# A change to a kernel

A Trainium2 kernel in raw Bass. Each change is traced through the code before it is run; then its result is given, and at the end why.

## The inputs

From the reference program:

~~~python
D_MODEL = 1024
BATCH = 1
SEQ = 256
DEPTH = 2
HEAD_DIM = 64
RET_HEADS = 4
RET_DK = 64
RET_DV = 128
DIL_HEADS = 4
SB_HEADS = 4
MIX_WIDTH = RET_HEADS * RET_DV + DIL_HEADS * HEAD_DIM + SB_HEADS * HEAD_DIM
IN_SIZES = (RET_HEADS * RET_DK, RET_HEADS * RET_DK, RET_HEADS * RET_DV, RET_HEADS * RET_DV,
            DIL_HEADS * HEAD_DIM, DIL_HEADS * HEAD_DIM, DIL_HEADS * HEAD_DIM,
            SB_HEADS * HEAD_DIM, SB_HEADS * HEAD_DIM, SB_HEADS * HEAD_DIM)
IN_WIDTH = sum(IN_SIZES)
D_FF = 2816
BLOCK = 128
RET_CHUNK = 128
WINDOWS = (128, 512, 2048)
DILATIONS = (1, 4, 16)
ROPE_THETA = 10000.0
ALPHA = (2.0 * DEPTH) ** 0.25
BETA = (8.0 * DEPTH) ** -0.25
LN_EPS = 1e-5
GN_EPS = 1e-6
FFN_RES = 0.5
N_MOD = 9
GRID_W = 64
CTX_LEN = 256
N_Q_HEADS = 8
N_KV_HEADS = 2
ATTN_WIDTH = N_Q_HEADS * HEAD_DIM
KV_WIDTH = N_KV_HEADS * HEAD_DIM
Q_BLOCK = 128
POOL_WINDOWS = (2, 4, 8, 16)
N_POOL_GROUPS = 4
POOL_GROUP_DIM = 128
CONV_WIDTH = D_MODEL
CONV_K = 3
def setup_inputs(seed=0):
    out = dict(first_inputs(seed))
    for name, value in second_inputs(seed + 1).items():
        if name != "x":
            out[name + "_2"] = value
    return out
def setup_inputs(seed=0):
    import zlib
    import numpy as np
    out = dict(_drawn_inputs(seed))
    spreads = {}
    factors = {'b_ada': 5.326,
     'ctx_2': 8.0,
     'c_ctx_2': 5.193,
     'b_mod_2': 8.0,
     'q_norm_g_2': 8.0,
     'k_norm_g_2': 8.0,
     'pool_scale_2': 8.0}
    for name, (base, spread) in spreads.items():
        noise = np.random.default_rng([zlib.crc32(name.encode()), seed]).standard_normal(out[name].shape)
        drawn = base * np.exp(spread * noise) if base else spread * noise
        out[name] = __import__('jax').numpy.asarray(drawn.astype(out[name].dtype))
    for name, factor in factors.items():
        out[name] = (out[name] * factor).astype(out[name].dtype)
    return out
~~~

## The kernel

This version passes the check below. Parts that the changes do not touch are left out, as marked.

~~~python
from contextlib import ExitStack
import numpy as np
import concourse.bass as bass
from concourse import mybir
F32 = mybir.dt.float32
R32 = mybir.dt.float32r
ALU = mybir.AluOpType
ACT = mybir.ActivationFunctionType
AX_X = mybir.AxisListType.X
P = 128
S = 256
TT = S // P
D = 1024
KC = D // P
# ... lines 15 to 45 left out
SLOTS = 12
# ... lines 47 to 52 left out
    def at(self, name, inst=0):
        return inst * len(self.names) + self.names.index(name) + 1
    def sig(self, name):
        assert self.names[self.next] == name, (self.names[self.next], name)
        self.next = (self.next + 1) % len(self.names)
        return self.s
# ... lines 59 to 95 left out
    pool = np.zeros((4, S, S))
    for g, w in enumerate((2, 4, 8, 16)):
        for q in range(S):
            lo, hi = max(q - w // 2, 0), min(q + w // 2, S)
            pool[g, lo:hi, q] += 1.0 / (hi - lo)
            pool[g, q, q] -= 1.0
    out["pool"] = pool.reshape(4, TT, P, S).transpose(2, 0, 1, 3).astype(np.float32)
    return out
CONSTS = ("ident", "ones", "later", "strict", "decay", "windows", "closed", "rope1")
CONSTS2 = ("pool", "w_grp", "rope2", "qk_gain", "p_scale", "w_router", "conv_w", "slot_no")
def build(nc, A, out):
    with ExitStack() as ctx:
        def sb(name, shape):
            return ctx.enter_context(nc.sbuf_tensor(name, shape, F32))
        def sem(name):
            return ctx.enter_context(nc.semaphore(name))
        def steps(name, names):
            return Steps(sem(name), names)
        ds = bass.ds
# ... lines 115 to 122 stand in the diff
        scr = sb("scr", [P, SCR])
        W_mod = sb("W_mod", [P, 2, 2048])
        x_tok = sb("x_tok", [P, TT, D])
        uT = sb("uT", [P, KC, S])
        y_tok = tmp
        first_mod = [W_mod[:, 0, :], W_mod[:, 1, :]] + [W[:, s, :] for s in (6, 7, 3, 4, 5)] + [W_mod[:, 0, :]]
        gate_row = sb("gate_row", [P, D])
        gain_row = sb("gain_row", [P, D])
        att_0 = sb("att_0", [P, D])
        mod_acc = sb("mod_acc", [P, D])
        mod_bias = sb("mod_bias", [P, 256])
        mod_out = sb("mod_out", [P, 256])
        first_row = [mod_out, mod_acc[:, 0:256]]
        cond = sb("cond", [P, JOBS, KC])
        cond_now = sb("cond_now", [P, KC, 32])
        mix_bias = [mod_bias, cond_now[:, :, :].rearrange("p k n -> p (k n)")]
        mix_acc = [mod_acc, att_0, mod_acc, mod_acc, mod_acc]
        cvec = sb("cvec_sb", [P, 2, 3, KC])
        ctx_mod = cvec[:, 0, 0:2, :]
        shift_c = sb("shift_c", [P, KC])
        scale_c = sb("scale_c", [P, KC])
        u_scale = sb("u_scale", [P, KC])
        u_shift = sb("u_shift", [P, KC])
        gain_c = sb("gain_c", [P, KC])
        bias_c = sb("bias_c", [P, KC])
        inv = sb("inv", [P, TT])
        stats = sb("stats", [P, 8, 6])
        mv = sb("mv", [P, 8, 2])
        rstd = sb("rstd", [P, 8])
        neg_max = sb("neg_max", [P, 2, 4])
        den = sb("den", [P, 16])
        key_max = sb("key_max", [P, 16])
        K = {n: sb("k_" + n, list(A[n].shape)) for n in CONSTS}
        qm = sb("qm", [P, 12, S])
        psum = ctx.enter_context(nc.psum_tensor("psum", [P, 8, 512], F32))
        def part(of, at, *shape):
            n = int(np.prod(shape))
            v = of[:, at:at + n]
            names = "abcd"[:len(shape)]
            if len(shape) > 1:
                v = v.rearrange(f"p ({' '.join(names)}) -> p {' '.join(names)}", **dict(zip(names[:-1], shape)))
            return v
        def carve(at, *shape):
            assert at + int(np.prod(shape)) <= SCR, (at, shape)
            return part(scr, at, *shape)
        silu_g = part(att_0, 0, 2, S)
        h_now = part(att_0, 512, 2, S)
        gu_hi = part(parts, 0, 2, 2, KC, P)
        gu_lo = part(parts, 4096, 2, 2, KC, P)
        d_hi = part(parts, 8192, 2, D)
        d_lo = part(parts, 10240, 2, D)
        u_hi = part(parts, 12288, KC, S)
        u_lo = part(parts, 14336, KC, S)
        h_hi = part(parts, 16384, 2, S)
        h_lo = part(parts, 16896, 2, S)
        proj = carve(0, TT, IN_W)
        kT = carve(6144, 6, S)
        att = [part(att_0, 0, 2, 3 * P), y_tok[:, :, 0:3 * P]]
# ... lines 181 to 184 left out
        proj2 = carve(0, TT, MIX2_W)
        ctx_kv = carve(2560, TT, 256)
        kT2 = carve(3072, 512)
        prob = carve(3584, 2, 512)
        probT = carve(4608, 2, 512)
        ctx_uT = carve(5632, KC, S)
        squares = carve(5632, TT, 12 * HD)
        pooledT = part(att_0, 0, 4, S)
        ctx_tok = part(qm[:, 4:12, :].rearrange("p a b -> p (a b)"), 0, TT, D)
        wm0, wm1 = W_mod[:, 0, :], W_mod[:, 1, :]
        pool_c = part(wm0, 0, 4, TT, S)
        bias_late = wm0[:, 0:D]
        w_grp = part(wm1, 0, 4, P)
        rope2 = part(wm1, 512, 2, TT, 32)
        qk_gain = part(wm1, 640, 2, HD)
        p_scale = wm1[:, 768:772]
        routeT = part(wm1, 800, 2, 32)
        slot_no = wm1[:, 880:1008]
        route = part(wm1, 1024, 4, S)
        w_router = part(mod_acc, 0, LAYERS, KC * EXPERTS)
# ... lines 205 to 214 stand in the diff
        e_h = carve(4608, S)
        e_hT = carve(4864, 2, P)
        spare = [wm0, part(qm[:, :, :].rearrange("p a b -> p (a b)"), 0, 2048), tmp[:, :, :].rearrange("p a b -> p (a b)"),
                 uT[:, :, :].rearrange("p a b -> p (a b)")]
        R = carve(5120, D)
        G_now = carve(6144, TT, P)
        GT = carve(6400, S)
        sel = carve(6656, TT, EXPERTS * CAP)
        s_const = sem("constants_loaded")
        s_cvec = sem("conditions_loaded")
        pe_cols = sem("first_columns_in_psum")
        s_const2 = sem("constants2_loaded")
        s_x = sem("x_loaded")
        landed = [sem(f"landed{s}") for s in range(SLOTS)]
        spare_landed = [sem(f"spare_landed{s}") for s in range(SPARE)]
        first_landed = [sem(f"first_mod_landed{c}") for c in range(8)]
        mod_landed = [sem(f"mod_landed{s}") for s in range(2)]
        mod_freed = [sem(f"mod_freed{s}") for s in range(2)]
        bias_landed = sem("mod_bias_landed")
# ... lines 234 to 245 left out
        u_low = sem("uT_low")
# ... lines 247 to 262 left out
        pn_x = sem("x_tok_tiles")
        s_ctx = sem("ctx_loaded")
        ctx_cols = sem("ctx_shift_scale_landed")
        qm_clean = sem("qm_zeroed_again")
        tr_pe = sem("turned_banks")
        tr_act = sem("uT_half_act")
        tr_dve = sem("uT_half_dve")
        s_out = sem("out_stored")
        m_pe = steps("mixer_pe", "p30 p31 p40 p41 p50 qk2 p51 qk3 p00 qk4 qk5 A0 p01 A1 B0 p10 C0 A2 B1 p11 C1 A3 B2 p20 C2 "
                     "qk0 qk1 B3 A4 C3 A5 C4 C5 p21 out".split())
        m_act = steps("mixer_act", "ev30 ev31 ev40 ev41 ev50 qk2 ev51 ev00 qk4 exp0 ev01 ln1 PT0 ev10 exp2 a1 ev11 PT2 ln3 "
                      "ev20 qk0 a3 gn_sqrt ev21 silu_g".split())
        m_dve = steps("mixer_dve", "rot1 qk3 qk5 max0 p0 na1 rot0 lk1 max2 s1 y0 am1 p2 y1 na3 lk3 y2 qk1 s3 r4 am3 r5 y3 "
                      "gn_var y".split())
        m2_pe = steps("mix2_pe", "c0 c1 p00 p01 p10 p11 p02 p12 kT q pool0 pool1 S0 S1 grp0 grp1 T0 S2".split()
                      + sum([([f"T{n + 1}"] if n < 15 else []) + [f"V{n}"] + ([f"S{n + 3}"] if n < 13 else [])
                             for n in range(16)], [])
                      + ["yT0", "yT1", "out"])
        m2_act = steps("mix2_act", "c0 c1 p00 p01 p10 p11 rms p02 p12 kT q e0 e1 grp0 grp1 PT0".split()
# ... lines 282 to 290 stand in the diff
        e_pe = steps("expert_pe", [f"k{k}" for k in range(KC)] + ["gT", "hT"] + [f"d{q}" for q in range(4)] + ["out"])
        e_act = steps("expert_act", ["silu", "hT", "R"])
        e_dve = steps("expert_dve", ["xG", "h", "gT", "R"])
        FFN_TILES = 2 * LAYERS * TILES
        MIXIN_S, MIXOUT_S = (7, 0, 6, 1, 2), (3, 4, 5, 8)
        STEPS = 2 * PAIRS + 1
        LAYER_FILLS = [STEPS + 1] * 3 + [STEPS] * 3 + [3] + [2] * 5
        fills = [LAYERS * n for n in LAYER_FILLS]
        before = {}
        for phase, slots_, units in (("in", MIXIN_S, 1), ("out", MIXOUT_S, 1), ("moe0", range(SLOTS), 2 * EXPERTS),
                                     ("cin", range(SLOTS), 1), ("cout", range(4), 1),
                                     ("moe1", range(SLOTS), 2 * EXPERTS)):
            for s in slots_:
                before[phase, s] = fills[s]
                fills[s] += units - (2 if phase.startswith("moe") and s < SPARE else 0)
        def slot_landed(phase, s):
            return 16 * before[phase, s] + 16 * (2 if phase.startswith("moe") else 1)
        def expert_landed(layer, s, e, first):
            return e * 32 + (slot_landed(f"moe{layer}", s) - (32 if s < SPARE and not first else 0))
        block = ctx.enter_context(nc.Block())
        @block.sync
        def _(sp):
# ... lines 313 to 342 left out
            def step_weights(l, k, parity, j, used, between=lambda: None):
# ... lines 344 to 346 left out
                for n in range(2):
                    src = A[names[n]][ds(l, 1), :, ds(j * STEP, STEP)]
                    sp.dma_start(part(W[:, b + n, :], 0, KC, STEP), src.rearrange("a (k p) n -> p (a k) n", p=P)
                                 ).then_inc(landed[b + n], 16)
# ... lines 351 to 353 left out
                sp.dma_start(part(W[:, b + 2, :], 0, 2, D), src.rearrange("a (k p) n -> p (a k) n", p=P)
                             ).then_inc(landed[b + 2], 16)
# ... lines 356 to 370 left out
            for l in range(LAYERS):
# ... lines 372 to 375 left out
                for u in range(MIX_USES):
# ... lines 377 to 379 left out
                    if u < 2:
                        sp.wait_ge(pn_x, l * 6 + 2)
# ... lines 382 to 386 left out
                    if u < MIX_IN_USES:
                        g, half = MIX_GROUPS[u // 2], u % 2
                        src = A["w_in"][ds(l, 1), 512 * half:512 * half + 512, 512 * g:512 * g + 512]
                        dst = part(W[:, s, :], 0, 4, 512)
                    else:
                        r0 = 256 * (u - MIX_IN_USES)
                        src = A["w_out"][ds(l, 1), r0:r0 + 256, :]
                        dst = part(W[:, s, :], 0, 2, D)
                    sp.dma_start(dst, src.rearrange("a (k p) n -> p (a k) n", p=P)).then_inc(landed[s], 16)
                ffn_stream(l, 1)
            sp.wait_ge(m_pe.s, m_pe.at("out", LAYERS - 1))
            for g in (2, 0, 1, 3, 4):
# ... lines 399 to 402 left out
                sp.dma_start(part(W[:, s, :], 0, KC, 256),
                             A["w_mix_in"][:, 256 * g:256 * g + 256].rearrange("(k p) n -> p k n", p=P)
                             ).then_inc(landed[s], 16)
            def rows_of(w, s, g):
                sp.dma_start(part(W[:, s, :], 0, 2, D), w[256 * g:256 * g + 256, :].rearrange("(k p) n -> p k n", p=P)
                             ).then_inc(landed[s], 16)
# ... lines 409 to 412 left out
            def expert_slot(layer, e, s, into=None, done=None):
                if s < KC:
                    to = W[:, s, :] if into is None else into
                    for n, w in enumerate((A["w_exp_gate"], A["w_exp_up"])):
                        sp.dma_start(to[:, D * n:D * n + D], w[layer, ds(e, 1), P * s:P * s + P, :]
                                     .rearrange("a p n -> p (a n)")).then_inc(landed[s] if done is None else done, 16)
                else:
                    r0 = 256 * (s - KC)
                    sp.dma_start(part(W[:, s, :], 0, 2, D), A["w_exp_down"][layer, ds(e, 1), r0:r0 + 256, :]
                                 .rearrange("a (k p) n -> p (a k) n", p=P)).then_inc(landed[s], 32)
            def slot_use(s):
                return f"k{s}" if s < KC else f"d{s - KC}"
            def expert_stream(layer, first_wait):
# ... lines 426 to 429 left out
                for s in range(SPARE):
                    if s == 2:
                        sp.wait_ge(pn_x, 2 * (6 + 2 * layer) + 4)
# ... lines 433 to 449 left out
            for u in range(12):
                sp.wait_ge(e_pe.s, e_pe.at(slot_use(u), EXPERTS - 1))
                c0 = D * (u % 3) + 256 * (u // 3)
                sp.dma_start(part(W[:, u, :], 0, KC, 256), A["w_conv_in"][:, c0:c0 + 256]
                             .rearrange("(k p) n -> p k n", p=P)).then_inc(landed[u], 16)
            for s in range(4):
                sp.wait_ge(cv_pe.s, cv_pe.at(f"f{2 * (s // 3) + 1}"))
                rows_of(A["w_conv_out"], s, s)
            free = {s: (cv_pe.s, cv_pe.at(f"f{2 * (s // 3) + 1}")) for s in range(4, SLOTS)}
            free |= {s: (cv_pe.s, cv_pe.at("out")) for s in range(4)}
            expert_stream(1, free)
            for t in range(TT):
                sp.wait_ge(pn_x, 2 + 2 * 9 + t + 1)
# ... lines 463 to 465 left out
        def _(pool):
# ... lines 467 to 480 left out
            def gate(s, row, need=None):
                if need is not None:
                    pool.wait_ge(mod_stored, need)
                pool.wait_ge(pn_x, s * 2 + 2)
# ... lines 485 to 505 left out
            pool.memset(qm[:, 0:6, :], 0.0).then_inc(zeroed, 1)
            pool.memset(qm[:, 6:12, :], 0.0).then_inc(zeroed, 1)
# ... lines 508 to 528 left out
            pool.memset(qm[:, 4:8, :], 0.0).then_inc(qm_clean, 1)
# ... lines 530 to 541 left out
        def _(pe):
            ident = K["ident"]
            def mod_quarter(job, done, c, bank=6, first=None):
# ... lines 545 to 553 left out
                for kk in range(2):
                    for q in range(4):
                        ins = pe.matmul(psum[32 * q:32 * q + 32, bank, 0:256], cond_now[:, 2 * c + kk, :],
                                        part(w, 0, 2, D)[:, kk, 256 * q:256 * q + 256],
                                        start=(c == 0 and kk == 0), stop=(c == 3 and kk == 1), skip_group_check=True)
                ins.then_inc(mod_freed[c % 2], 1)
            def mod_sum(job, bank=6, acc=mod_acc):
                pe.wait_ge(mod_freed[1], job * 2 + 2)
                pe.wait_ge(mod_taken, job)
                for q in range(4):
                    ins = pe.matmul(psum[32 * q:32 * q + 32, bank, 0:256], K["ones"][:, 0:32], acc[:, 256 * q:256 * q + 256],
                                    start=True, stop=True, skip_group_check=True)
# ... lines 566 to 575 left out
            def turn_tile(ready, t):
                pe.wait_ge(pn_x, ready)
# ... lines 578 to 582 left out
            def turn_tiles(first):
                for t in range(TT):
                    turn_tile(first + t, t)
# ... lines 586 to 590 left out
            def ffn(l, k):
                f0 = 1 + l * (2 * TILES) + k * TILES
                def gate_up(t, i=0):
# ... lines 594 to 596 left out
                    for g in range(2):
                        for n, (w, u) in enumerate(((gu_hi, u_hi), (gu_lo, u_hi), (gu_hi, u_lo))):
                            if t == 0 and g == 0 and n == 2:
                                pe.wait_ge(u_low, l * 2 + (k + 1))
# ... lines 601 to 605 left out
                def down(t, i=0):
                    pe.wait_ge(lo_d, f0 + i * 4 + (t + 1))
                    pe.wait_ge(dve_h, f0 + i * 4 + (t + 1))
                    for tt in range(TT):
                        for n, (h_, w) in enumerate(((h_hi, d_hi), (h_hi, d_lo), (h_lo, d_hi))):
                            for h in range(2):
                                ins = pe.matmul(psum[:, 2 * tt + h, :], h_[:, t % 2, P * tt:P * tt + P],
                                                w[:, t % 2, 512 * h:512 * h + 512], start=(t == 0 and n == 0),
                                                stop=(t == TILES - 1 and n == 2), skip_group_check=True)
# ... lines 615 to 628 left out
            def times_rows(src, slots, between=lambda: None):
                at = []
                for tt in range(TT):
                    for kc in range(KC):
                        if tt == 0 and kc % 2 == 0:
                            at.append(slots(kc // 2))
                        w = part(W[:, at[kc // 2], :], 0, 2, D)
                        for h in range(2):
                            ins = pe.matmul(psum[:, 2 * tt + h, :], src[:, kc, P * tt:P * tt + P],
                                            w[:, kc % 2, 512 * h:512 * h + 512], start=(kc == 0), stop=(kc == KC - 1),
                                            skip_group_check=True)
# ... lines 640 to 643 left out
            def mixer(l):
                def slot(u):
                    s = MIX_S[u]
                    n = STEPS // 2 + 2 if s < 3 else MIX_S[:u + 1].count(s)
                    pe.wait_ge(landed[s], (l * LAYER_FILLS[s] + n) * 16)
                    return s
                def project(g, t, bank):
                    for kc in range(KC):
                        u = 2 * MIX_GROUPS.index(g) + kc // 4
                        s = slot(u) if kc % 4 == 0 else MIX_S[u]
                        ins = pe.matmul(psum[:, bank, :], uT[:, kc, P * t:P * t + P],
                                        part(W[:, s, :], 0, 4, 512)[:, kc % 4, :], start=(kc == 0), stop=(kc == KC - 1))
# ... lines 656 to 665 left out
                def scores(b):
                    kind, hb = ATT[b]
                    for hh in range(2):
                        q, k_ = qm[:, NH * kind + 2 * hb + hh, :], kT[:, 2 * kind + hb, :]
# ... lines 670 to 677 left out
                def second(b):
# ... lines 679 to 685 left out
                    else:
                        pe.wait_ge(m_dve.s, m_dve.at(f"lk{b}", l))
                        for hh in range(2):
                            lk = stb_z[:, hh, :]
                            pe.matmul(bk[:, hh, 0:3 * P], K["later"][:, :], lk, start=True, stop=False, skip_group_check=True)
                            ins = pe.matmul(bk[:, hh, P:S], K["ones"][:, :], lk[:, S:3 * P], start=False, stop=True,
                                            skip_group_check=True)
# ... lines 693 to 774 left out
                times_rows(uT, lambda u: slot(MIX_IN_USES + u), lambda: row_sum(4)).then_inc(m_pe.sig("out"), 1)
# ... lines 776 to 785 left out
            for l in range(LAYERS):
                turn_tiles(6 * l + 1)
                turned(l * 4)
                ffn(l, 0)
                turn_tiles(6 * l + 3)
                turned(l * 4 + 1)
                mixer(l)
                turn_tiles(6 * l + 5)
# ... lines 794 to 797 left out
            def in_slot(phase, s):
                pe.wait_ge(landed[s], slot_landed(phase, s))
                return s
            for t in range(TT):
                turn_tile(13 + t, t)
                s = in_slot("in", MIXIN_S[2]) if t == 0 else MIXIN_S[2]
                if t == 0:
                    pe.wait_ge(pn_var, 11)
                for kc in range(KC):
                    ins = pe.matmul(psum[:, t, 0:256], ctx_uT[:, kc, P * t:P * t + P], part(W[:, s, :], 0, KC, 256)[:, kc, :],
# ... lines 808 to 810 left out
            for t, b in ((0, 0), (0, 1), (1, 0), (1, 1), (0, 2), (1, 2)):
                if t == 0 and b < 2:
                    pe.wait_ge(m2_act.s, m2_act.at(f"c{b}"))
                for n, g in enumerate(((0, 1), (2,), (3, 4))[b]):
                    s = in_slot("in", MIXIN_S[g]) if t == 0 else MIXIN_S[g]
                    for kc in range(KC):
                        ins = pe.matmul(psum[:, 3 * t + b, 256 * n:256 * n + 256], uT[:, kc, P * t:P * t + P],
                                        part(W[:, s, :], 0, KC, 256)[:, kc, :], start=(kc == 0), stop=(kc == KC - 1))
# ... lines 819 to 838 left out
            def qk2(n):
                h, t = n // 2, n % 2
                pe.matmul(psum[:, 4 + n % 2, :], qm[:, 2 * (h % 4) + h // 4, P * t:P * t + P], kT2[:, :],
# ... lines 842 to 879 left out
            times_rows(uT, lambda u: in_slot("out", MIXOUT_S[u])).then_inc(m2_pe.sig("out"), 1)
            def experts(layer):
                for t in range(TT):
                    for kc in range(KC):
                        ins = pe.matmul(psum[:, 4, EXPERTS * t:EXPERTS * t + EXPERTS], uT[:, kc, P * t:P * t + P],
# ... lines 885 to 890 left out
                pe.wait_ge(r_dve.s, r_dve.at("slot", layer))
# ... lines 892 to 903 left out
                def expert(e, first, extra=False):
                    E = e + EXPERTS * layer
                    pe.wait_ge(e_dve.s, e_dve.at("xG", E))
                    for kc in range(KC):
# ... lines 908 to 910 left out
                        else:
                            pe.wait_ge(landed[kc], expert_landed(layer, kc, e, first))
                            w = part(W[:, kc, :], 0, 2, 4, 256)
                        for q in range(4):
                            ins = pe.matmul(psum[32 * q:32 * q + 32, 4, :].rearrange("p (g n) -> p g n", g=2),
                                            xe_now[:, kc, :], w[:, :, q, :], start=(kc == 0), stop=(kc == KC - 1),
                                            skip_group_check=True)
# ... lines 918 to 934 left out
                    for c in range(KC):
                        s = KC + c // 2
                        if c % 2 == 0:
                            pe.wait_ge(landed[s], expert_landed(layer, s, e, first))
                        for q in range(4):
                            ins = pe.matmul(psum[32 * q:32 * q + 32, 6, 0:256], e_hT[:, c % 2, 32 * (c // 2):32 * (c // 2) + 32],
                                            part(W[:, s, :], 0, 2, D)[:, c % 2, 256 * q:256 * q + 256],
                                            start=(c == 0), stop=(c == KC - 1), skip_group_check=True)
                        if c % 2:
                            ins.then_inc(e_pe.sig(f"d{c // 2}"), 1)
                    pe.wait_ge(e_act.s, e_act.at("R", E))
                    pe.wait_ge(e_dve.s, e_dve.at("R", E))
                    if first:
                        pe.wait_ge(r_act.s, r_act.at("s6", layer))
                        pe.wait_ge(r_dve.s, r_dve.at("s7", layer))
                    for tt in range(TT):
                        for h in range(2):
                            ins = pe.matmul(psum[:, 2 * tt + h, :], GT[:, P * tt:P * tt + P], R[:, 512 * h:512 * h + 512],
                                            start=first, stop=True, skip_group_check=True)
                    ins.then_inc(e_pe.sig("out"), 1)
                expert(0, True)
                expert(1, False, True)
                with pe.Fori(2, EXPERTS) as e:
                    expert(e, False)
            turn_tiles(15)
            turned(10)
            experts(0)
            turn_tiles(17)
            turned(11)
# ... lines 964 to 977 stand in the diff
            turn_tiles(19)
            turned(12)
            experts(1)
        @block.scalar
        def _(act):
            copy = ACT.Identity
            def mod_row(job, row=mod_out):
                act.wait_ge(mod_taken, job + 1)
                act.dma_start(mod_rows[ds(job, 1), :].rearrange("a (h n) -> (a h) n", h=4), row[0:97:32, :]
                              ).then_inc(mod_stored, 16)
            def turn(inst):
                for b in range(2):
                    act.wait_ge(tr_pe, inst * 4 + (b + 1))
                    for q in range(2):
                        ins = act.activation(uT[:, 2 * b + q, :], psum[:, 4 + b, S * q:S * q + S], copy)
                ins.then_inc(tr_act, 1)
            def turn_tiles(inst, s, split=False):
                act.wait_ge(tr_pe, inst * 4 + 3)
                for kc in range(KC // 2):
                    src = psum[:, 6, P * kc:P * kc + P]
                    ins = act.activation(uT[:, kc, P:S], src, copy, bias=u_shift[:, kc:kc + 1], scale=u_scale[:, kc:kc + 1])
                if split:
                    act.drain()
                    ins = act.activation(u_hi[:, 0:4, :], uT[:, 0:4, :], copy)
                ins.then_inc(tr_act, 1)
            def turn_first(inst, s):
                act.wait_ge(cols_ready, s + 1)
                for kc in range(KC):
# ... lines 1006 to 1008 left out
                    ins = act.activation(uT[:, kc, 0:P], src, copy, bias=u_shift[:, kc:kc + 1], scale=u_scale[:, kc:kc + 1])
# ... lines 1010 to 1013 left out
            def norm_turn(s, inst, split=False):
                root(s - 1, 0)
                turn_first(inst, s)
                root(s - 1, 1)
                turn_tiles(inst, s, split)
# ... lines 1019 to 1022 left out
            def high_gate_up(l, k, t, i=0):
                f0 = 1 + l * (2 * TILES) + k * TILES
                b, n = weights(l, k, t, i)
                if t % 2 == 0:
                    act.wait_ge(landed[b], n)
                    act.wait_ge(landed[b + 1], n)
                act.wait_ge(pe_gu, f0 + i * 4 + (t - 1) if t else max(f0 - 1, 1))
                for g in range(2):
                    ins = act.activation(gu_hi[:, t % 2, g, :, :],
                                         part(W[:, b + g, :], 0, KC, STEP)[:, :, P * (t % 2):P * (t % 2) + P], copy)
                ins.then_inc(hi_gu, 1)
            def ffn(l, k, then=None):
                f0 = 1 + l * (2 * TILES) + k * TILES
                def high_down(t, i=0):
                    b, n = weights(l, k, t, i)
                    if t % 2 == 0:
                        act.wait_ge(landed[b + 2], n)
                    act.wait_ge(pe_down, f0 + i * 4 + (t - 1) if t else f0)
                    act.activation(d_hi[:, t % 2, :], part(W[:, b + 2, :], 0, 2, D)[:, t % 2, :], copy
# ... lines 1042 to 1062 left out
            def mixer(l):
                def evacuate(g, t, bank):
                    act.wait_ge(m_pe.s, m_pe.at(f"p{g}{t}", l))
                    act.activation(proj[:, t, 512 * g:512 * g + 512], psum[:, bank, :], copy).then_inc(m_act.sig(f"ev{g}{t}"), 1)
                def row_out(n):
                    mod_row(l * JOBS_LAYER + (FIRST_JOBS + PAIRS + n))
                def heads(g, bank):
# ... lines 1070 to 1072 left out
                    for hh in range(2):
                        rows_ = slice(64 * hh, 64 * hh + 64)
                        act.activation(qm[rows_, NH * kind + 2 * hb + hh, :], bk[rows_, 0:S], copy)
                    act.activation(kT[:, 2 * kind + hb, :], bk[:, S:2 * S], copy).then_inc(m_act.sig(f"qk{g}"), 1)
# ... lines 1077 to 1088 left out
                def p_turned(b):
                    act.wait_ge(m_pe.s, m_pe.at(f"B{b}", l))
                    act.activation(dil_pT, psum[:, 4 + 2 * (b % 2):6 + 2 * (b % 2), 0:3 * P], copy
# ... lines 1092 to 1134 left out
            for l in range(LAYERS):
                if l == 0:
                    turn_first(0, 0)
                    turn_tiles(0, 0, split=True)
                    for t in range(2):
                        high_gate_up(0, 0, t)
                else:
                    norm_turn(3, 4, split=True)
                ffn(l, 0)
                norm_turn(3 * l + 1, 4 * l + 1)
# ... lines 1145 to 1147 left out
                norm_turn(3 * l + 2, 4 * l + 3, split=True)
# ... lines 1149 to 1151 left out
            act.activation(ctx_mod[:, 1, :], ctx_mod[:, 1, :], copy, bias=K["ones"][:, 0:1])
            act.drain()
            for b in range(4):
# ... lines 1155 to 1157 left out
                for q in range(2):
                    kc = 2 * b + q
                    ins = act.activation(ctx_uT[:, kc, :], psum[:, 4 + b, S * q:S * q + S], copy, bias=ctx_mod[:, 0, kc:kc + 1],
# ... lines 1161 to 1164 left out
            turn_tiles(9, 6)
            for t in range(TT):
                act.wait_ge(m2_pe.s, m2_pe.at(f"c{t}"))
                act.activation(ctx_kv[:, t, :], psum[:, t, 0:256], copy).then_inc(m2_act.sig(f"c{t}"), 1)
            def columns_out(t, b):
                c, w = ((0, 512), (512, 256), (768, 512))[b]
                act.wait_ge(m2_pe.s, m2_pe.at(f"p{t}{b}"))
                act.activation(proj2[:, t, c:c + w], psum[:, 3 * t + b, 0:w], copy).then_inc(m2_act.sig(f"p{t}{b}"), 1)
# ... lines 1173 to 1180 left out
            act.activation(kT2[:, :], psum[:, 4, :], copy).then_inc(m2_act.sig("kT"), 1)
            act.wait_ge(m2_pe.s, m2_pe.at("q"))
            act.wait_ge(qm_clean, 1)
            for j in (2, 3):
                for g in range(2):
                    rows_ = slice(64 * g, 64 * g + 64)
                    ins = act.activation(qm[rows_, 2 * j + g, :], psum[rows_, 6, S * (j % 2):S * (j % 2) + S], copy)
# ... lines 1188 to 1193 left out
            for n in range(16):
                if n < 15:
                    exp2(n + 1)
                if n == 0:
                    for i in range(2):
                        act.wait_ge(m2_pe.s, m2_pe.at(f"grp{i}"))
                        for g in (2 * i, 2 * i + 1):
                            ins = act.activation(uT[:, 4 + g, :], psum[:, 2 + i, S * (g % 2):S * (g % 2) + S], copy, scale=p_scale[:, g:g + 1])
                        ins.then_inc(m2_act.sig(f"grp{i}"), 1)
                act.wait_ge(m2_pe.s, m2_pe.at(f"T{n}"))
                act.activation(probT[:, n % 2, :], psum[:, 6 + n % 2, :], copy).then_inc(m2_act.sig(f"PT{n}"), 1)
            act.wait_ge(m2_pe.s, m2_pe.at("yT0"))
            act.activation(uT[:, 0:2, :], part(psum[:, 4, :], 0, 2, S), copy).then_inc(m2_act.sig("yT0"), 1)
            def experts(layer):
# ... lines 1208 to 1212 left out
                for kc in (0, 2, 4, 6):
                    act.wait_ge(r_pe.s, r_pe.at(f"g{kc}", layer))
                    act.activation(xeT[:, kc, 0:P], psum[:, kc, 0:P], copy, bias=u_shift[:, kc:kc + 1], scale=u_scale[:, kc:kc + 1]
                                   ).then_inc(r_act.sig(f"g{kc}"), 1)
                def expert(e, first):
                    E = e + EXPERTS * layer
                    act.wait_ge(e_pe.s, e_pe.at("k7", E))
                    act.activation(e_silu[:, :], psum[:, 4, 0:256], ACT.Silu).then_inc(e_act.sig("silu"), 1)
                    if first:
                        for kc in (0, 2, 4, 6):
                            act.wait_ge(r_pe.s, r_pe.at(f"s{kc}", layer))
                            act.activation(xeT[:, kc, P:4 * P], psum[:, kc % 4, 0:3 * P], copy, bias=u_shift[:, kc:kc + 1],
                                           scale=u_scale[:, kc:kc + 1]).then_inc(r_act.sig(f"s{kc}"), 1)
                    act.wait_ge(e_pe.s, e_pe.at("hT", E))
                    act.activation(e_hT[:, :, :], part(psum[:, 5, :], 0, 4, P)[:, 0:2, :], copy).then_inc(e_act.sig("hT"), 1)
                    act.wait_ge(e_pe.s, e_pe.at("d3", E))
                    for q in range(2):
                        ins = act.activation(R[32 * q:32 * q + 32, 256 * q:256 * q + 256], psum[32 * q:32 * q + 32, 6, 0:256], copy)
                    ins.then_inc(e_act.sig("R"), 1)
                expert(0, True)
                with act.Fori(1, EXPERTS) as e:
# ... lines 1234 to 1241 stand in the diff
                bk = psum[:, 4 + 2 * (fb % 2), :]
                act.activation(conv_c[:, fb % 2, :], bk[:, S:2 * S], copy)
                act.activation(conv_b[:, fb % 2, :], bk[:, 0:S], copy).then_inc(cv_act.sig(f"f{fb}"), 1)
            norm_turn(9, 12)
            experts(1)
            for t in range(TT):
                root(9, t)
        @block.vector
        def _(dve):
            mul, add, sub = ALU.mult, ALU.add, ALU.subtract
            def mod_blocks(job, done, b0, b1, acc=mod_acc):
                for b in range(b0, b1):
                    c, kk = b // 2, b % 2
                    if b:
                        dve.drain()
                    if kk == 0 or b == b0:
                        dve.wait_ge(mod_landed[c % 2], job * 32 + 16 * (c // 2 + 1 - 2 * FIRST_JOBS))
                    w = part(W_mod[:, c % 2, :], 0, 2, D)[:, kk, :]
# ... lines 1260 to 1290 left out
            def turn(inst):
                for b in (2, 3):
                    dve.wait_ge(tr_pe, inst * 4 + (b + 1))
                    for q in range(2):
                        ins = dve.tensor_copy(uT[:, 2 * b + q, :], psum[:, 4 + b, S * q:S * q + S])
                ins.then_inc(tr_dve, 1)
            def turn_tiles(inst, split=False):
                dve.wait_ge(tr_pe, inst * 4 + 4)
                for kc in range(KC // 2, KC):
                    src = psum[:, 7, P * (kc % 4):P * (kc % 4) + P]
                    ins = dve.tensor_scalar(uT[:, kc, P:S], src, u_scale[:, kc:kc + 1], u_shift[:, kc:kc + 1], mul, add)
                if split:
                    dve.wait_ge(tr_first, 1 + UT_TURNS.index(inst))
                    dve.drain()
                    ins = dve.tensor_copy(u_hi[:, 4:8, :], uT[:, 4:8, :])
                ins.then_inc(tr_dve, 1)
                if split:
                    dve.drain()
                    for h in (1, 0):
                        if h == 0:
                            dve.wait_ge(tr_act, inst + 2)
                        ks = slice(4 * h, 4 * h + 4)
                        ins = dve.tensor_tensor(u_lo[:, ks, :], uT[:, ks, :], u_hi[:, ks, :].bitcast(F32), sub)
                    ins.then_inc(u_low, 1)
# ... lines 1315 to 1324 left out
            def norm(s, summed, alpha, res, eps, last=False):
# ... lines 1326 to 1345 left out
                def scaled(t):
                    dve.wait_ge(pn_sqrt, 2 * s + t + 1)
                    dve.reciprocal(inv[:, t:t + 1], rstd[:, t:t + 1])
                    if last:
                        dve.scalar_tensor_tensor(tmp[:, t, :], tmp[:, t, :], mv[:, t, 0:1], gain_row[:, :], sub, mul)
                        dve.drain()
                        dve.scalar_tensor_tensor(x_tok[:, t, :], tmp[:, t, :], inv[:, t:t + 1], bias_late[:, :], mul, add
                                                 ).then_inc(pn_x, 1)
                    else:
                        dve.drain()
                        dve.tensor_scalar(x_tok[:, t, :], tmp[:, t, :], mv[:, t, 0:1], inv[:, t:t + 1], sub, mul).then_inc(pn_x, 1)
# ... lines 1357 to 1362 left out
            def low_gate_up(l, k, t, i=0):
# ... lines 1364 to 1367 left out
                for g in range(2):
                    ins = dve.tensor_tensor(gu_lo[:, t % 2, g, :, :],
                                            part(W[:, b + g, :], 0, KC, STEP)[:, :, P * (t % 2):P * (t % 2) + P],
                                            gu_hi[:, t % 2, g, :, :].bitcast(F32), sub)
                ins.then_inc(lo_gu, 1)
            def ffn(l, k, then=None):
                f0 = 1 + l * (2 * TILES) + k * TILES
                s = 3 * l + 2 * k
                def low_down(t, i=0):
# ... lines 1377 to 1379 left out
                    dve.tensor_tensor(d_lo[:, t % 2, :], part(W[:, b + 2, :], 0, 2, D)[:, t % 2, :],
                                      d_hi[:, t % 2, :].bitcast(F32), sub).then_inc(lo_d, 1)
                def hidden(t, i=0):
# ... lines 1383 to 1390 left out
                    dve.tensor_tensor(lo, h_, hi.bitcast(F32), sub).then_inc(dve_h, 1)
# ... lines 1392 to 1414 left out
            def rotate(l, kind, table):
                for t in range(TT):
# ... lines 1417 to 1426 left out
                    dve.tensor_tensor(x4[:, :, 0, :], a4[:, :, 0, :], b4[:, :, 0, :], sub)
# ... lines 1428 to 1432 left out
            def mixer(l):
# ... lines 1434 to 1440 left out
                def heads(g, bank):
# ... lines 1442 to 1444 left out
                    for hh in range(2):
                        rows_ = slice(64 * hh, 64 * hh + 64)
                        dve.tensor_copy(qm[rows_, NH * kind + 2 * hb + hh, :], bk[rows_, 0:S])
# ... lines 1448 to 1488 left out
                def keeps(b):
                    dve.wait_ge(m_act.s, m_act.at(f"ln{b}", l))
                    dve.scalar_tensor_tensor(att[b % 2], stb_z, 0.0, stb_l, ALU.min, sub)
                    dve.drain()
                    dve.tensor_tensor(stb_z, att[b % 2], stb_z, sub)
# ... lines 1494 to 1558 left out
                for t in range(TT):
                    for h in range(NH):
                        n = NH * t + h
                        dve.tensor_scalar(y_tok[:, t, RDV * h:RDV * h + RDV], psum[:, t, RDV * h:RDV * h + RDV],
                                          mv[:, n, 0:1], rstd[:, n:n + 1], sub, mul)
# ... lines 1564 to 1581 left out
            dve.engine_nop().then_inc(pn_x, 2)
            dve.wait_ge(mod_stored, 16 * FIRST_JOBS)
            for l in range(LAYERS):
                s = 3 * l
                turn_tiles(4 * l, split=True)
# ... lines 1587 to 1592 left out
                turn_tiles(4 * l + 1)
# ... lines 1594 to 1601 left out
                turn_tiles(4 * l + 3, split=True)
# ... lines 1603 to 1607 left out
            turn_tiles(9)
# ... lines 1609 to 1631 left out
            for t in range(TT):
# ... lines 1633 to 1641 left out
                dve.tensor_tensor(x[:, :, :, 0], a[:, :, :, 0], b[:, :, :, 0], sub)
# ... lines 1643 to 1645 left out
            for j in (0, 1):
                for g in range(2):
                    rows_ = slice(64 * g, 64 * g + 64)
                    ins = dve.tensor_copy(qm[rows_, 2 * j + g, :], psum[rows_, 5, S * j:S * j + S])
# ... lines 1650 to 1667 left out
            dve.tensor_copy(uT[:, 2:4, :], part(psum[:, 5, :], 0, 2, S)).then_inc(m2_dve.sig("yT1"), 1)
# ... lines 1669 to 1671 left out
            def experts(layer):
# ... lines 1673 to 1697 left out
                dve.tensor_tensor(route[X, 3, :], route[X, 3, :], route[X, 1, :], mul).then_inc(r_dve.sig("slot"), 1)
# ... lines 1699 to 1720 left out
                    dve.wait_ge(e_pe.s, e_pe.at("gT", E))
                    dve.tensor_copy(GT[:, :], psum[:, 7, 0:S]).then_inc(e_dve.sig("gT"), 1)
                    if first:
                        for kc in (1, 3, 5, 7):
                            dve.wait_ge(r_pe.s, r_pe.at(f"s{kc}", layer))
                            dve.tensor_scalar(xeT[:, kc, P:4 * P], psum[:, kc % 4, 0:3 * P], u_scale[:, kc:kc + 1],
                                              u_shift[:, kc:kc + 1], mul, add).then_inc(r_dve.sig(f"s{kc}"), 1)
                        dve.wait_ge(r_act.s, r_act.at("s6", layer))
                        dve.drain()
                        times_gain(7 + 2 * layer)
                    dve.wait_ge(e_pe.s, e_pe.at("d3", E))
                    for q in (2, 3):
                        ins = dve.tensor_copy(R[32 * q:32 * q + 32, 256 * q:256 * q + 256], psum[32 * q:32 * q + 32, 6, 0:256])
                    ins.then_inc(e_dve.sig("R"), 1)
                expert(0, True)
                plus_bias(7 + 2 * layer)
                with dve.Fori(1, EXPERTS) as e:
                    expert(e, False)
            turn_tiles(10)
# ... lines 1740 to 1751 stand in the diff
                dve.tensor_scalar(conv_z[:, q, :], conv_s[:, q, 0:S], conv_w[:, fb, 0:1], None, mul)
                for j in (1, 2):
                    dve.drain()
                    dve.scalar_tensor_tensor(conv_z[:, q, :], conv_s[:, q, j:j + S], conv_w[:, fb, j:j + 1], conv_z[:, q, :], mul, add)
                dve.drain()
                dve.tensor_tensor(conv_yT[:, fb, :], conv_z[:, q, :], conv_b[:, q, :], mul).then_inc(cv_dve.sig(f"f{fb}"), 1)
            plus_bias(8)
            columns(9, (tr_act, 13))
            norm(8, ((acc_t0, 8), (cv_pe.s, cv_pe.at("out"))), ALPHA, None, NORM_EPS)
            turn_tiles(12)
            experts(1)
            norm(9, ((e_pe.s, e_pe.at("out", 2 * EXPERTS - 1)),) * 2, ALPHA, None, NORM_EPS, last=True)
def kernel(**inputs):
    import concourse.bacc as bacc
    from concourse.bass_utils import run_bass_kernel_spmd as run
    def cols(v):
        v = np.asarray(v)
        return np.ascontiguousarray(np.moveaxis(v.reshape(v.shape[:-1] + (KC, P)), -1, 0))
    g = {k: np.asarray(v) for k, v in inputs.items()}
# ... lines 1771 to 1799 left out
~~~

## The check

Each version is built for the chip and then run in the instruction-level simulator with its race detector on. The run must end, and the outputs must be finite and agree with the reference within bounds. A version can fail by a data race, a semaphore race, a deadlock, NaN or inf, wrong values, a read of memory that it has not written, or a refusal by the build. The simulator fills memory that was never written with NaN and refuses most reads of bytes that still belong to an earlier tile.

## Change 1, to the kernel above

~~~diff
--- before.py
+++ after.py
@@ -115,8 +115,8 @@
         ctx.enter_context(nc.allow_non_contiguous_dma(reason="modulation rows are read as columns"))
         mod_rows = nc.dram_tensor("mod_rows", [JOBS, D], F32, kind="Internal").ap()
         SCR = 7680
-        with nc.sbuf_tensor("below_parts", [P, 8, 2048], F32):
-            with nc.sbuf_tensor("parts", [P, 17408], R32) as parts:
+        with nc.sbuf_tensor("low_slots", [P, 8, 2048], R32) as low_slots:
+            with nc.sbuf_tensor("parts", [P, 19968], R32) as parts:
                 pass
         W = sb("W", [P, SLOTS, 2048])
         tmp = sb("tmp", [P, TT, D])
@@ -205,10 +205,15 @@
         conv_w = part(mod_acc, 256, KC, 3)
         top8 = mod_acc[:, 300:308]
         conv_s = carve(0, 2, S + 2)
-        conv_b = carve(600, 2, S)
-        conv_c = carve(1200, 2, S)
-        conv_z = carve(1800, 2, S)
-        conv_yT = carve(3000, KC, S)
+        conv_b = carve(516, 2, S)
+        conv_c = carve(1028, 2, S)
+        conv_z = part(att_0, 0, 2, S)
+        conv_yT = uT
+        conv_hi = [part(parts, at, KC, P) for at in (17920, 18944, 16384, 8192, 9216)]
+        def conv_weight(fb, n):
+            s = 3 * (fb // 2) + n
+            slot = low_slots[:, s, :] if s < 8 else parts[:, 2048 * (s - 8):2048 * (s - 7)]
+            return part(slot, 0, KC, 2 * P)[:, :, P * (fb % 2):P * (fb % 2) + P]
         xeT = carve(0, KC, EXPERTS * CAP)
         xe_now = carve(4096, KC, CAP)
         e_silu = carve(4352, S)
@@ -282,9 +287,11 @@
                        + sum([([f"e{n + 1}"] if n < 15 else []) + [f"PT{n}"] for n in range(1, 16)], []) + ["yT0"])
         m2_dve = steps("mix2_dve", ["sq", "rope", "q", "pool0", "pool1"] + [f"max{n}" for n in range(16)]
                        + ["y", "yT1"])
-        cv_pe = steps("conv_pe", [f"f{fb}" for fb in range(KC)] + ["out"])
+        cv_pe = steps("conv_pe", sum([[f"f{fb}a", f"f{fb}"] for fb in range(KC)], []) + ["out"])
         cv_act = steps("conv_act", [f"f{fb}" for fb in range(KC)])
         cv_dve = steps("conv_dve", [f"f{fb}" for fb in range(KC)])
+        conv_high = sem("conv_weights_high")
+        conv_low = sem("conv_weights_low")
         r_pe = steps("router_pe", ["logits", "affT", "slotT"] + [f"g{k}" for k in range(KC)] + [f"s{k}" for k in range(KC)])
         r_act = steps("router_act", ["exp"] + [f"{a}{k}" for a in "gs" for k in (0, 2, 4, 6)])
         r_dve = steps("router_dve", ["max", "aff", "slot", "sel"] + [f"{a}{k}" for a in "gs" for k in (1, 3, 5, 7)])
@@ -964,14 +971,23 @@
             for fb in range(KC):
                 if fb >= 2:
                     pe.wait_ge(cv_dve.s, cv_dve.at(f"f{fb - 2}"))
-                for n in range(3):
-                    s = 3 * (fb // 2) + n
-                    if fb % 2 == 0:
-                        in_slot("cin", s)
+                for n, p in ([(n, p) for p in range(3) for n in range(3)] if fb == 0 else
+                             [(n, p) for n in range(3) for p in range(3)]):
+                    at = 3 * fb + n
+                    if p == 0:
+                        pe.wait_ge(conv_high, at + 1)
+                    if p == 1 and at == 0:
+                        pe.wait_ge(u_low, 5)
+                    if p == 2:
+                        pe.wait_ge(conv_low, at + 1)
+                    w = conv_weight(fb, n) if p == 2 else conv_hi[at % 5]
+                    u = u_lo if p == 1 else u_hi
                     o = psum[:, 4 + 2 * (fb % 2) + n // 2, S * (n % 2):S * (n % 2) + S]
                     for kc in range(KC):
-                        ins = pe.matmul(o, part(W[:, s, :], 0, KC, 256)[:, kc, P * (fb % 2):P * (fb % 2) + P], uT[:, kc, :],
-                                        start=(kc == 0), stop=(kc == KC - 1))
+                        ins = pe.matmul(o, w[:, kc, :], u[:, kc, :], start=(n != 1 and p == 0 and kc == 0),
+                                        stop=(p == 2 and kc == KC - 1), skip_group_check=True)
+                    if (n, p) == (0, 2):
+                        ins.then_inc(cv_pe.sig(f"f{fb}a"), 1)
                 ins.then_inc(cv_pe.sig(f"f{fb}"), 1)
             pe.wait_ge(cv_dve.s, cv_dve.at("f7"))
             times_rows(conv_yT, lambda u: in_slot("cout", u)).then_inc(cv_pe.sig("out"), 1)
@@ -1234,8 +1250,23 @@
                     expert(e, False)
             norm_turn(7, 10)
             experts(0)
-            norm_turn(8, 11)
+            def conv_rounded(fb, n):
+                at = 3 * fb + n
+                if fb % 2 == 0:
+                    s = 3 * (fb // 2) + n
+                    act.wait_ge(landed[s], slot_landed("cin", s))
+                if at == 3:
+                    act.wait_ge(pn_x, 18)
+                if at >= 5:
+                    act.wait_ge(cv_pe.s, cv_pe.at(f"f{(at - 5) // 3}a" if (at - 5) % 3 == 0 else f"f{(at - 5) // 3}"))
+                act.activation(conv_hi[at % 5], conv_weight(fb, n).bitcast(F32), copy).then_inc(conv_high, 1)
+            for n in range(3):
+                conv_rounded(0, n)
+            norm_turn(8, 11, split=True)
             for fb in range(KC):
+                if fb < KC - 1:
+                    for n in range(3):
+                        conv_rounded(fb + 1, n)
                 act.wait_ge(cv_pe.s, cv_pe.at(f"f{fb}"))
                 if fb >= 2:
                     act.wait_ge(cv_dve.s, cv_dve.at(f"f{fb - 2}"))
@@ -1740,12 +1771,23 @@
             experts(0)
             columns(8)
             norm(7, ((e_pe.s, e_pe.at("out", EXPERTS - 1)),) * 2, ALPHA, None, NORM_EPS)
-            turn_tiles(11)
+            def conv_rest(fb, n):
+                dve.wait_ge(conv_high, 3 * fb + n + 1)
+                dve.tensor_tensor(conv_weight(fb, n), conv_weight(fb, n).bitcast(F32), conv_hi[(3 * fb + n) % 5].bitcast(F32), sub
+                                  ).then_inc(conv_low, 1)
+            turn_tiles(11, split=True)
+            for n in range(3):
+                conv_rest(0, n)
+            dve.memset(conv_s[:, :, 0:S + 2:S + 1], 0.0)
+            for n in range(3):
+                conv_rest(1, n)
             times_gain(8)
-            dve.memset(conv_s[:, :, 0:S + 2:S + 1], 0.0)
             dve.drain()
             for fb in range(KC):
                 q = fb % 2
+                if 1 <= fb < KC - 1:
+                    for n in range(3):
+                        conv_rest(fb + 1, n)
                 dve.wait_ge(cv_act.s, cv_act.at(f"f{fb}"))
                 dve.tensor_tensor(conv_s[:, q, 1:S + 1], conv_c[:, q, :], psum[:, 5 + 2 * q, 0:S], mul)
                 dve.drain()
~~~

### Trace

1. Hunks in order.
   - Allocation: the dead tensor becomes `low_slots` [P,8,2048] R32; `parts` grows from 17408 to 19968 floats.
   - Conv buffers: `conv_b`/`conv_c` move in `scr`, `conv_z` goes to `att_0`, `conv_yT` becomes `uT`; five `conv_hi` buffers and `conv_weight` are added.
   - Steps: `cv_pe` gains `f{fb}a`; semaphores `conv_high` and `conv_low` are added.
   - PE: three passes (hi·hi, hi·lo, rest·hi) into banks 4 to 7.
   - ACT: `conv_rounded` writes `conv_hi`, three calls before `norm_turn(8, 11, split=True)`.
   - DVE: `conv_rest` subtracts in place; `turn_tiles(11)` becomes split; the `conv_s` memset moves.

2. Where do the aliases lie? Counting floats from the base of `W`: `W` is 0..24576, `tmp` 24576..26624, `scr` 26624..34304, `W_mod[:,0,:]` 34304..36352. `parts` starts at 8·2048 = 16384 and ends at 36352, exactly the end of `W_mod[:,0,:]`. It is freed at once, so no new space is held. `parts[0:8192]` is slots 8 to 11, which agrees with `conv_weight` for s ≥ 8.

3. The `conv_hi` offsets, each 1024 floats: 17920 is `wm0[0:1024]`, 18944 is `wm0[1024:2048]`, 16384 is `scr` 6144..7168, 8192 is `tmp[:,0,:]`, 9216 is `tmp[:,1,:]`. `u_hi` is `scr` 2048..4096 and `u_lo` is `scr` 4096..6144. `conv_s`, `conv_b`, `conv_c` take `scr` 0..1540. These do not overlap one another.

4. PSUM flags. For fb=0, n=0 and n=1 share bank 4 and n=2 has bank 5. `start=(n != 1 and p == 0 and kc == 0)` clears bank 4 once at n=0; n=1 then finds clear bits and overwrites, and later passes accumulate. The Trainium skill's PSUM page gives exactly this idiom, first_mm only on the first matmul of that bank with disjoint columns. With fb=0 ordered p outer, n=1 still comes after the n=0 start and no later start hits bank 4. This is sound.

5. Can the new waits form a cycle? ACT at=0,1,2 needs slots only. at=3 waits `pn_x` 18: the count is 2 at the start plus 2 per norm, so norm 7 brings it to 18, already needed by `norm_turn(8, ...)`. at=5 waits `f0a`, which needs `conv_low` 1, posted by DVE before `conv_rest(1, ...)`. at=6 and 7 wait `f0`; at=8 waits `f1a`, which needs `conv_high` 4 and `conv_low` 4, both earlier. The last, at=23, waits (18%3=0) `f6a`. In the middle, at=12 waits `f2` (7//3=2), covering the last use of buffer 2 at at=7. No cycle appears.

6. In-place `conv_rest` overwrites the weight that ACT read; `conv_high` at 3·fb+n+1 orders it. PE reads it only after `conv_low`. The reload of slots 0 to 2 by `w_conv_out` waits `f1`, the last use of both halves.

7. First writes of `conv_hi`: who still uses the bytes? Take at=0 and at=1, `wm0`. It is `spare[0]`, the landing place used by the second expert. ACT waits `landed[0]` and `landed[1]` for "cin", whose loads waited for `k0` and `k1` of the last expert, long after that use. ACT has also finished its own last expert.

8. Take at=2, `scr` 6144..7168. By the carve lines `G_now` is 6144.., `GT = carve(6400, S)` is 6400..6656 and `sel` starts at 6656. `R` is 5120..6144 and stays outside. `GT` is the stationary operand of the expert output: `pe.matmul(psum[:, 2 * tt + h, :], GT[:, P * tt:P * tt + P], R[...])`.

9. What does ACT wait for before this write? `conv_rounded(0, 2)` has `act.wait_ge(landed[s], slot_landed("cin", s))` with s=2; at is neither 3 nor ≥ 5. That load is issued after `sp.wait_ge(e_pe.s, e_pe.at(slot_use(u), EXPERTS - 1))`, which for u=2 is `k2` of the last expert. It lies far before that expert's `out`.

10. Does ACT's own program give the order? Its last expert work waits `d3`, writes `R` and increments `e_act` "R". PE waits for exactly that (`e_act.at("R", E)` and `e_dve.at("R", E)`) before the four output matmuls. So those reads of `GT` come after ACT's last expert instruction, and ACT goes on to at=0, 1, 2 with no wait on `e_pe` "out". Before the change, `norm_turn(8, 11)` came next here; the three calls are now placed ahead of it, and the `pn_x` 18 wait that would imply norm 7 (itself waiting on `out`) is applied only at at=3.

11. Could the time cover it? By the Trainium skill's ScalarE page a [128, 1024] ACTIVATE takes about 1 µs, so the third starts about 2 µs after `R`. PE has still to wait for DVE's `R` and then runs four 512-column fp32 matmuls, the second pair loading `GT[:, 128:256]`. Even where timing is kind, no semaphore orders the write after the read. If the write wins, half the last expert's contribution is scaled by weights.

12. Is `sel` or `G_now` caught too? `G_now` feeds the gT transpose of the last expert, and `sel` only earlier matmuls that fill `xeT`; both precede `d3`, on which ACT waited. Only `GT` is exposed.

13. Remaining places. `conv_hi[3]` and `[4]` in `tmp` wait for norm 7's final `x_tok` write through `pn_x` 18. `conv_yT` over `uT` is written by DVE after its own `u_lo` reads and after `tr_act`. The layer-1 load of `spare[0]` over `wm0` depends on lines left out, and is left undecided. `memset` of `conv_s` touches `scr` 0..516, the old `xeT`, after norm 7.

14. Weighing: the arithmetic, flags and wait chain hold. The write of `conv_hi[2]` over `GT` has no order against PE's output matmuls of the last layer-0 expert, and exists on every schedule for a detector that follows waits. The expected result is a data race reported in SBUF, ahead of any wrong values.

Verdict before the run: it fails with a data race (chance of passing: 7 in 100).

### Result

The version read memory that it had not written, or went out of bounds.

~~~text
RuntimeError: Attempt to read data for sbuf tensor low_slots (id: 6) accessed memory that's potentially conflicting with
  - W (line 109, 
~~~

## Trying a fix

The message says that a read through `low_slots` met bytes that belong to `W`; line 109 is given for `W`, and the text is cut there. `conv_weight(0, 0)` selects `low_slots[:, 0, :]`, the address of slot 0. The "cin" load writes that slot through `W`, so the first `act.activation(conv_hi[0], conv_weight(0, 0).bitcast(F32), ...)` reads another tensor's bytes. `conv_rest` repeats the slip, and slots 8 to 11 do so through `parts`. Landed weights must be read through `W`; only the rest, written and then read as R32, should go through the alias. That keeps the split and the R32 operand. The unordered write of `conv_hi[2]` over `GT`, steps 8 to 10, also needs a wait on the last expert's `out`, at `at == 2` alone.

~~~diff
--- before.py
+++ after.py
@@ -215,4 +215,7 @@
             slot = low_slots[:, s, :] if s < 8 else parts[:, 2048 * (s - 8):2048 * (s - 7)]
             return part(slot, 0, KC, 2 * P)[:, :, P * (fb % 2):P * (fb % 2) + P]
+        def conv_landed(fb, n):
+            s = 3 * (fb // 2) + n
+            return part(W[:, s, :], 0, KC, 2 * P)[:, :, P * (fb % 2):P * (fb % 2) + P]
         xeT = carve(0, KC, EXPERTS * CAP)
         xe_now = carve(4096, KC, CAP)
@@ -1256,9 +1259,11 @@
                     s = 3 * (fb // 2) + n
                     act.wait_ge(landed[s], slot_landed("cin", s))
+                if at == 2:
+                    act.wait_ge(e_pe.s, e_pe.at("out", EXPERTS - 1))
                 if at == 3:
                     act.wait_ge(pn_x, 18)
                 if at >= 5:
                     act.wait_ge(cv_pe.s, cv_pe.at(f"f{(at - 5) // 3}a" if (at - 5) % 3 == 0 else f"f{(at - 5) // 3}"))
-                act.activation(conv_hi[at % 5], conv_weight(fb, n).bitcast(F32), copy).then_inc(conv_high, 1)
+                act.activation(conv_hi[at % 5], conv_landed(fb, n), copy).then_inc(conv_high, 1)
             for n in range(3):
                 conv_rounded(0, n)
@@ -1774,5 +1779,5 @@
             def conv_rest(fb, n):
                 dve.wait_ge(conv_high, 3 * fb + n + 1)
-                dve.tensor_tensor(conv_weight(fb, n), conv_weight(fb, n).bitcast(F32), conv_hi[(3 * fb + n) % 5].bitcast(F32), sub
+                dve.tensor_tensor(conv_weight(fb, n), conv_landed(fb, n), conv_hi[(3 * fb + n) % 5].bitcast(F32), sub
                                   ).then_inc(conv_low, 1)
             turn_tiles(11, split=True)
~~~

Every landed weight is now read through its writer `W`, and each rest through the alias that wrote it. The odd half of a slot is read through `W` after its even half went to the alias, which needs ownership kept by byte. The new wait cannot form a cycle, since `out` needs nothing that ACT does later. A hidden risk is `R`: `u_lo` covers `scr` 5120 to 6144, and zeros outside its diagonal blocks may be set only once in left-out lines. Chance of passing: 57 in 100.

The patched version was refused by the build.

~~~text
DOES NOT COMPILE: (TensorTensor: I-8723)Source Kernel "kernel:"File "kernel.py",line 1781 [INTERNAL_ERROR] [NCC_IBIR228] State buffer allocation failed: total size of tensors that need to be allocated in state buffer to execute I-8723 exceeds state buffer per-partition capacity.
Total accessed bytes per partition: 243720
Tensor details:
W: 98304 Bytes per Partition and total of: 12582912 Bytes in SB
parts: 79872 Bytes per Partition and total of: 10223616 Bytes in SB
low_slots: 65536 Bytes per Partition and total of: 8388608 Bytes in SB
SB partition size: 229376
[cut]
~~~

### A second try, on top of the first

The run does not disprove the first cause; its patch fell short. Reading through `W` makes one `conv_rest` instruction name three tensors: `W` 98304 bytes, `parts` 79872 and `low_slots` 65536. They come to 243712, and the message counts 243720 against 229376. The build adds whole tensors, although these overlap. For s ≥ 8 only `W` and `parts` are named, 178176 bytes, which fits. Splitting `low_slots` into two tensors of four slots gives at most 98304 + 79872 + 32768 = 210944, while `parts` keeps its address. One further clobber of change 1 is mended: `u_lo` covers `R`, `scr` 5120 to 6144, whose printed writes fill only diagonal blocks while PE reads every column. Its zeros are likely set in left-out lines, perhaps once; a memset after the last convolution block restores them.

~~~diff
--- before.py
+++ after.py
@@ -116,5 +116,6 @@
         mod_rows = nc.dram_tensor("mod_rows", [JOBS, D], F32, kind="Internal").ap()
         SCR = 7680
-        with nc.sbuf_tensor("low_slots", [P, 8, 2048], R32) as low_slots:
+        with (nc.sbuf_tensor("low_slots", [P, 4, 2048], R32) as low_slots,
+              nc.sbuf_tensor("mid_slots", [P, 4, 2048], R32) as mid_slots):
             with nc.sbuf_tensor("parts", [P, 19968], R32) as parts:
                 pass
@@ -213,5 +214,8 @@
         def conv_weight(fb, n):
             s = 3 * (fb // 2) + n
-            slot = low_slots[:, s, :] if s < 8 else parts[:, 2048 * (s - 8):2048 * (s - 7)]
+            if s < 8:
+                slot = (low_slots, mid_slots)[s // 4][:, s % 4, :]
+            else:
+                slot = parts[:, 2048 * (s - 8):2048 * (s - 7)]
             return part(slot, 0, KC, 2 * P)[:, :, P * (fb % 2):P * (fb % 2) + P]
         def conv_landed(fb, n):
@@ -1803,4 +1807,5 @@
                 dve.drain()
                 dve.tensor_tensor(conv_yT[:, fb, :], conv_z[:, q, :], conv_b[:, q, :], mul).then_inc(cv_dve.sig(f"f{fb}"), 1)
+            dve.memset(R[:, :], 0.0)
             plus_bias(8)
             columns(9, (tr_act, 13))
~~~

The largest sum falls to 210944 bytes plus the message's 8, below 229376, and both halves still lie over slots 0 to 7. At the memset, DVE has waited through `cv_act` for `cv_pe` f7, so every read of `u_lo` is over; `R` is next written after later DVE increments. The open risks are ownership coarser than bytes within a slot, a left-out writer of `R` on another engine, and live bytes under the other aliases. Chance of passing: 62 in 100.

The patched version passed the check.

The run confirms that matching names and the split tensors clear both refusals; the patched version was not run on a chip. Both refusals were cleared by names alone: the reads through `W` and the split leave every address as it was, so there only the check and the build are satisfied. Only the added wait and the `R` memset change what the program does. The in-place subtraction stays. ACT's third rounding can no longer overlap the last expert's output matmuls. Neither that wait nor the `R` memset, a guess at left-out lines, was tested alone.

## Why change 1 failed

One rule decides it. The check refuses most reads of bytes that still belong to an earlier tile, and the message shows that it counts `W` and `low_slots` as two owners. A second rule refused only the first try: the build adds, for one instruction, the full size of each tensor it names, shared bytes included. Before the change, `part(W[:, s, :], 0, KC, 256)` read the name that the load wrote.

For the first read only the checker objects: the addresses are the same, and `act.wait_ge(landed[s], slot_landed("cin", s))` precedes it.

The trace in hindsight. Step 6 stopped short: the orders it names are right. It said "In-place `conv_rest` overwrites the weight that ACT read" and checked only the semaphore order, taking `low_slots` and `W` as interchangeable; step 2 had likewise compared addresses alone. The removed line `part(W[:, s, :], 0, KC, 256)` beside the unchanged DMA into `W` showed the mismatch.

The race of steps 8 to 11 stands on the printed lines, but no run reports it: the first stopped elsewhere, and the patched version has the wait on the last expert's `out`. Step 14 is false in expecting it as the reported failure, since the refused read at at=0 precedes the write at at=2 in ACT's program. Step 13 also left out `R`, which `u_lo` covers; whether its zeros needed restoring rests on left-out lines.

To carry over. When a change adds a second tensor name over live SBUF bytes, check for each new read that its bytes were last written under that same name; equal addresses and a correct semaphore do not satisfy this checker. Then add up the full sizes of the tensors that each instruction names, since the build counts overlapping ones separately.
